# A change to a kernel

A Trainium2 kernel in Tile. Each change is traced through the code before it is run; then its result is given, and at the end why.

## The inputs

From the reference program:

~~~python
D_MODEL = 1024
BATCH = 1
SEQ = 256
DEPTH = 2
N_EVEN = (DEPTH + 1) // 2
N_ODD = DEPTH // 2
A_QK_DIM = 64
A_V_DIM = 2 * A_QK_DIM
A_WIDTH = D_MODEL // 2
A_HEADS = A_WIDTH // A_V_DIM
ROPE_DIM = A_QK_DIM // 4
ROPE_THETA = 500000.0
Q_BLOCK = 128
B_WIDTH = D_MODEL // 2
B_HEADS = 8
B_HEAD_DIM = B_WIDTH // B_HEADS
CONV_WIDTH = 4
LRU_C = 8.0
IN_WIDTH = 3 * A_WIDTH + 2 * B_WIDTH
POOL_WINDOWS = (2, 4, 8, 16)
POOL_GROUPS = len(POOL_WINDOWS)
POOL_GROUP_DIM = D_MODEL // POOL_GROUPS
FFN_DIM = 2816
N_EXPERTS = 8
TOP_K = 2
EXPERT_DIM = 3584
NORM_EPS = 1e-6
SUBLN_EPS = 1e-5
DEPTH_2 = 1
GRID_W = 64
CTX_LEN = 256
CHUNK = 64
F_TINY = 1e-30
DN_HEADS = 4
DN_DK = 128
DN_DV = 128
DN_QK = DN_HEADS * DN_DK
DN_V = DN_HEADS * DN_DV
CONV_K = 3
HG_HEADS = 4
HG_DK = 128
HG_DV = 128
HG_K = HG_HEADS * HG_DK
HG_V = HG_HEADS * HG_DV
N_GROUPS = 4
EXPERTS_PER_GROUP = 8
N_EXPERTS_2 = N_GROUPS * EXPERTS_PER_GROUP
TOP_K_IN_GROUP = 2
D_EXPERT = D_MODEL // 2
MOE_BLOCK = 128
def setup_inputs(seed=0):
    out = dict(first_inputs(seed))
    for name, value in second_inputs(seed + 1).items():
        if name != "x":
            out[name + "_2"] = value
    return out
def setup_inputs(seed=0):
    import zlib
    import numpy as np
    out = dict(_drawn_inputs(seed))
    spreads = {}
    factors = {'rg_ba': 8.0,
     'rg_bx': 8.0,
     'ctx_2': 4.888,
     'c_ctx_2': 8.0,
     'b_ada_2': 3.017,
     'g_mix_2': 8.0,
     'g_ffn_2': 5.401,
     'g_final_2': 7.408,
     'dn_norm_g_2': 8.0,
     'hg_norm_g_2': 8.0,
     'b_router_grp_2': 8.0,
     'b_router_exp_2': 35.772}
    for name, (base, spread) in spreads.items():
        noise = np.random.default_rng([zlib.crc32(name.encode()), seed]).standard_normal(out[name].shape)
        drawn = base * np.exp(spread * noise) if base else spread * noise
        out[name] = jnp.asarray(drawn.astype(out[name].dtype))
    for name, factor in factors.items():
        out[name] = (out[name] * factor).astype(out[name].dtype)
    return out
~~~

## The kernel

This version passes the check below. Parts that the changes do not touch are left out, as marked.

~~~python
import math
from itertools import chain, islice
from contextlib import ExitStack, contextmanager, nullcontext
import numpy as np
import concourse.bass as bass
import concourse.tile as tile
from concourse import mybir
F32 = mybir.dt.float32
F32R = mybir.dt.float32r
BF16 = mybir.dt.bfloat16
I32 = mybir.dt.int32
U32 = mybir.dt.uint32
# ... lines 13 to 16 left out
PSUM = bass.MemoryType.PSUM
# ... lines 18 to 44 left out
def pack_params(I):
    rows = np.zeros((256, 128), np.float32)
    for n, k in COLS:
        rows[COFF[n]:COFF[n] + k] = np.asarray(I[n]).reshape(k, 128)
    brow = np.concatenate([np.asarray(I[n]).reshape(-1) for n, _ in BROWS])
    return {"colrows": rows, "brow": np.ascontiguousarray(brow)}
# ... lines 51 to 79 left out
    slots = np.concatenate([np.arange(64)] + [np.arange(64, 96)] * 4 + [np.arange(64)])[None, :]
# ... lines 81 to 100 left out
    live, due = True, 0.0
# ... lines 102 to 116 left out
def share(main, side, n, cost):
    live, due = True, 0.0
    for _ in main:
        due += n
        while live and due > 0:
            c = cost()
            live = next(side, side) is not side
            due -= 1 + cost() - c
        yield
    if live:
        yield from side
# ... lines 128 to 130 left out
    def tile(self, shape, dt, name=None, tag=None, bufs=None):
        tag, bufs = self.tags.get(name, (tag or name, bufs))
        return self.p.tile(shape, dt, name=name, tag=tag, bufs=bufs)
class Kern:
    def __init__(self, tc, A):
        self.tc, self.nc, self.A = tc, tc.nc, A
        self.ring, self.turn = [], 0
        self.rows = 0
# ... lines 139 to 145 left out
    def pool(self, name, bufs=1, space=None, side=None, tags=None):
        kw = {} if space is None else {"space": space}
        if side:
            kw["side"] = side
        with self.tc.tile_pool(name=name, bufs=bufs, reuse_waits="tile", **kw) as p:
            yield TagPool(p, tags or {})
    def ps(self, tag):
        bufs, = [b for t, b in self.ps_tags if t == tag]
        return self.psp.tile([128, 512], F32, name="ps_" + tag, tag=tag, bufs=bufs)
    def turn_to(self, more=(), without=(), front=()):
        t = self.turn % len(self.ring) if self.ring else 0
        ring = [z for z in self.ring[t:] + self.ring[:t] if z not in without]
        self.ring, self.turn = [*front, *ring, *more], 0
    @contextmanager
    def slots_w(self, name, n):
        with self.pool(name, side="right") as p:
            new = [(p, f"{name}{j}") for j in range(n)]
            self.turn_to(new)
            yield
            self.turn_to(without=new)
    def setup(self):
# ... lines 167 to 174 left out
        rows = c.tile([128, 2, 128], F32, name="rows")
        nc.sync.dma_start(rows, A["colrows"].rearrange("(j p) f -> p j f", p=128))
# ... lines 177 to 192 left out
        with self.pool("ps0", space=PSUM) as pp:
            p = pp.tile([128, 512], F32, name="pcols")
            for j in range(2):
                nc.tensor.transpose(p[:, 128 * j:128 * j + 128], rows[:, j], self.ident)
# ... lines 197 to 248 left out
    def wslot(self):
        pool, tag = self.ring[self.turn % len(self.ring)]
        self.turn += 1
        return pool.tile([128, 2048], F32, name="w", tag=tag)
    def wload(self, src, slot=None):
        w = self.wslot() if slot is None else slot
# ... lines 255 to 271 left out
    def mm(self, out, l, r, start, stop):
        self.rows += int(np.prod(r.shape[1:])) * (4 if r.dtype == F32 else 1)
        return self.nc.tensor.matmul(out, lhsT=l, rhs=r, start=start, stop=stop, skip_group_check=True)
    def proj_tok(self, sp, w, ncol, xh, xl, accs, k0, nk, first, last):
        w = w.rearrange("p k f -> p (k f)")
        per = 1024 // ncol
        for kp in range(0, nk, per):
            m = min(per, nk - kp)
            hi, lo = self.split(sp, w[:, kp * ncol:(kp + m) * ncol], m * ncol)
            for t in range(2):
                s = slice(t * 128, t * 128 + 128)
                for kk in range(m):
                    k = kp + kk
                    a, b = hi[:, kk * ncol:(kk + 1) * ncol], lo[:, kk * ncol:(kk + 1) * ncol]
                    st, en = first and k == 0, last and k == nk - 1
# ... lines 287 to 369 left out
    def mixer(self):
# ... lines 371 to 377 left out
        mp = self.mix
        if True:
# ... lines 380 to 384 left out
            yield from self.to_T(xn, xh, xl, self.col("ln_mix_even", 0, 8), ("mm", "acc"))
# ... lines 386 to 400 left out
            def xgb():
                for j, nm in ((3, "xb"), (4, "gb")):
                    accs = [self.ps("acc"), self.ps("acc")]
                    for c2 in range(2):
                        w = self.wload(wi[:, :, j * 512 + 256 * c2:j * 512 + 256 * c2 + 256])
                        yield from self.proj_T(mp, w, 2, xh, xl, accs[c2:])
                    rec.send((nm, accs))
            def qkv():
                for j, nm in ((0, "q"), (1, "k"), (2, "v")):
                    accs = [self.ps("acc"), self.ps("acc")]
                    for kh in range(2):
                        w = self.wload(wi[:, 4 * kh:4 * kh + 4, j * 512:(j + 1) * 512])
                        yield from self.proj_tok(mp, w, 512, xh, xl, accs, 4 * kh, 4, kh == 0, kh == 1)
# ... lines 414 to 422 left out
            yield from xgb()
            yield from weave(qkv(), rec, 4)
# ... lines 425 to 429 left out
            for f in range(2):
                accs = [self.ps("acc"), self.ps("acc")]
                for k in (4, 0):
                    w = self.wload(wo[:, k:k + 4, f * 512:f * 512 + 512])
                    yield from self.proj_tok(mp, w, 512, ch, cl, accs, k, 4, k == 4, k == 0)
# ... lines 435 to 440 left out
            for t in range(2):
                last = nc.vector.tensor_scalar(self.dg[:, t], self.ident, self.rms(p1, ss, t), None, op0=ALU.mult)
            self.hold = sq, last
# ... lines 444 to 449 left out
    def proj_tok2(self, sp, w, nk, xh, xl, accs, k0, first, last):
        for k in range(nk):
            hi, lo = self.split(sp, w[:, k])
            for t in range(2):
                s = slice(t * 128, t * 128 + 128)
                st, en = first and k == 0, last and k == nk - 1
# ... lines 456 to 579 left out
    def attention(self, mp, ch, cl):
# ... lines 581 to 641 left out
        yield from pipeline([unit(hd) for hd in range(4)], 2)
    def ffn(self):
# ... lines 644 to 648 left out
        wd = A["ffn_wd"].rearrange("b (k p) f -> p (b k) f", p=128)
# ... lines 650 to 656 left out
        F = 2816
        with self.pool("ffn") as fp:
            groups = [(f, min(512, F - f)) for f in range(0, F, 512)]
            pend = None
            def up(f0, n):
# ... lines 662 to 665 left out
                for c2 in range(len(pg)):
                    g = self.wload(wg[:, :, f0 + 256 * c2:f0 + 256 * c2 + 256])
                    yield from self.proj_T(fp, g, 2, xh, xl, pg[c2:])
# ... lines 669 to 673 left out
                for c2 in range(len(pu)):
                    u = self.wload(wu[:, :, f0 + 256 * c2:f0 + 256 * c2 + 256])
                    yield from self.proj_T(fp, u, 2, xh, xl, pu[c2:])
# ... lines 677 to 683 left out
            def down(hh, hl, c0, nch):
                for c in range(0, nch, 2):
                    w = self.wload(wd[:, c0 + c:c0 + c + 2])
                    yield from self.proj_tok2(fp, w, 2, hh, hl, accs, c, c0 + c == 0, c0 + c + 2 == F // 128)
            for gi, (f0, n) in enumerate(groups):
                yield from up(f0, n)
                cur = self._h
                if pend:
                    yield from down(*pend)
                pend = cur
            yield from down(*pend)
        self.residual(accs)
    def poolmix(self):
# ... lines 697 to 700 left out
        with self.pool("pmx") as pp:
# ... lines 702 to 729 left out
            E = self.E1
# ... lines 731 to 872 left out
    def dn_pair(self, pool, ts, kT, qT, beta, g, tag, fine=False):
# ... lines 874 to 879 left out
        for d in range(2):
# ... lines 881 to 897 left out
            E = pool.tile([128, 4, 128], F32, name="dn_E", bufs=2)
# ... lines 899 to 941 left out
        F = pool.tile([128, 8, 128], F32, name="dn_F")
# ... lines 943 to 980 left out
    def dn_step(self, pool, R, d, t, kT, ktok, vtok, beta, s, s_new, o, first, last, tag, fine=False):
# ... lines 982 to 1006 left out
        if o is not None:
            for h in range(4):
                self.mm(hs(o, h), R["at"][:, h], vn[:, h], first and h == 0, last and s is None)
                if s is not None:
                    self.mm(hs(o, h), R["qs"][:, h], s[:, h], False, last)
# ... lines 1012 to 1054 left out
    def context(self, tag="misc"):
# ... lines 1056 to 1059 left out
        with self.pool("cx", tags=self.CX) as cp:
# ... lines 1061 to 1072 left out
            yield from self.to_T_mod(cp, ct, xh, xl, gain, self.modT[:, 0:8, 1], tag)
# ... lines 1074 to 1096 left out
            for n in range(2):
                ts = (n, 1 - n)
                yield from self.dn_pair(cp, ts, kT, None, beta, g, tag, True)
                R = self._pre
                for d in range(2):
                    s = self.dnS[:, d]
                    yield from self.dn_step(cp, R[d], d, ts[d], kT, ktok, vtok, beta, s if n else None, s, None, False,
# ... lines 1104 to 1138 left out
    def x_one(self, pool):
# ... lines 1140 to 1153 left out
        m1, m2 = m[:, 0], m[:, 1]
        nc.vector.tensor_scalar(m1, m1, 1e-6, None, op0=ALU.add)
        nc.vector.scalar_tensor_tensor(m2, m1, 1e-6, m2, op0=ALU.mult, op1=ALU.add)
# ... lines 1157 to 1159 left out
        for t in range(2):
            last = nc.vector.tensor_scalar(dg[:, t], self.ident, r[:, 1, t:t + 1], None, op0=ALU.mult)
        self.hold = sq, last
# ... lines 1163 to 1190 left out
    def mixer2(self, some, more):
# ... lines 1192 to 1196 left out
        with self.pool("hx") as hp:
            x, r, dg = self.x_one(hp)
            yield from self.to_T_mod(hp, [x[:, t] for t in range(2)], xh, xl, gain, self.modT[:, 0:8, 0], "pj", dg)
# ... lines 1200 to 1209 left out
        with self.pool("hg", tags=self.HG) as gp, self.pool("dn", tags=self.DN) as dp:
            yield from self.dn_proj(dp, p2, xh, xl)
            yield from weave(self.dn_chain(dp, odn), self.hg_main(gp, p2, xh, xl, ohg), 1)
            yield from fill
            self.router2(p2)
        more.enter_context(self.slots_w("wq", 3))
        with self.pool("post") as op:
            yield from self.merge(op, p2, xh, xl, odn, ohg, "pj")
# ... lines 1218 to 1247 left out
    def dn_chain(self, dp, odn):
# ... lines 1249 to 1251 left out
        for n in range(2):
            ts = (n, 1 - n)
            yield from self.dn_pair(dp, ts, kT, qT, beta, g, "dn")
            R = self._pre
            for d in range(2):
# ... lines 1257 to 1259 left out
                yield from self.dn_step(dp, R[d], d, t, kT, ktok, vtok, beta, s[d], sn, o, True, True, "dn")
# ... lines 1261 to 1365 left out
    def merge_pre(self, p2, xh, xl):
# ... lines 1367 to 1377 left out
        yield from self.gate_half(p2, xh, xl, self.sg0, 0)
    def merge(self, op, sp, xh, xl, odn, ohg, tag):
# ... lines 1380 to 1397 left out
        yield from self.gate_half(sp, xh, xl, sg1, 1)
# ... lines 1399 to 1404 left out
        for c2 in range(4):
            c = slice(2 * c2, 2 * c2 + 2)
            m, m2 = (fl(mrg[:, j:j + 2]) for j in (c2 % 2 * 4, c2 % 2 * 4 + 2))
            for b, dst in ((0, m), (1, m2)):
# ... lines 1409 to 1412 left out
            nc.vector.tensor_tensor(m, m, m2, op=ALU.add)
# ... lines 1414 to 1420 left out
        for f in range(2):
            accs = [self.ps(("dn", "hg")[f]) for _ in range(2)]
            for kh in range(2):
                w = self.wload(wo[:, 4 * kh:4 * kh + 4, f * 512:f * 512 + 512])
                yield from self.proj_tok(sp, w, 512, mh, ml, accs, 4 * kh, 4, kh == 0, kh == 1)
            fs = slice(f * 512, f * 512 + 512)
            for t in range(2):
                tmp = y2[:, t]
                nc.vector.tensor_tensor(tmp, accs[t], mr[:, fs], op=ALU.mult)
                nc.vector.tensor_tensor(self.h[:, t, fs], self.h[:, t, fs], tmp, op=ALU.add)
                nc.scalar.activation(sg1[:, 2 * t:2 * t + 2].rearrange("p a b -> p (a b)"), self.h[:, t, fs], AF.Square,
                                     accum_out=ss[:, t, f:f + 1])
            for k in range(4 * f, 4 * f + 4, 2):
                p = self.ps("pj")
                for kk in range(2):
                    for t in range(2):
                        nc.tensor.transpose(p[:, kk * 256 + t * 128:kk * 256 + t * 128 + 128],
                                            self.h[:, t, (k + kk) * 128:(k + kk) * 128 + 128], self.ident)
                dst = hT[:, k:k + 2].rearrange("p k t -> p (k t)")
                if k % 4:
                    nc.scalar.copy(dst, p)
                else:
                    nc.vector.tensor_copy(dst, p)
                for kk in range(2):
                    for t in range(2):
                        self.mm(pl[:, t * n:t * n + n], hT[:, k + kk, t * 128:t * 128 + 128], self.rw2[:, k + kk],
                                t == 0 and k + kk == 0, k + kk == 7)
            yield
        s2 = sp.tile([128, 2], F32, name="r2_s2")
        nc.vector.tensor_tensor(s2, ss[:, :, 0], ss[:, :, 1], op=ALU.add)
        r = self.rstd(sp, s2, D, 1e-6, w=2)
        self.rn = self.cst.tile([128, 2], F32, name="m2_r")
        nc.gpsimd.tensor_copy(self.rn, r)
        self.lg = self.cst.tile([128, 2, n], F32, name="m2_lg")
        for t in range(2):
            nc.vector.scalar_tensor_tensor(self.lg[:, t], pl[:, t * n:t * n + n], r[:, t:t + 1], self.cb2, op0=ALU.mult,
                                           op1=ALU.add)
    def router2(self, pool):
        nc, A = self.nc, self.A
        n = 36
        self.gain2 = self.mod_gain(self.col("g_ffn_2", 0, 8), 4, 0, "m2_g")
        bias = self.modT[:, 24:32, 0]
        rw = self.rw2 = pool.tile([128, 8, n], F32, name="rw2")
        for nm, c0, c1 in (("w_router_grp_2", 0, 4), ("w_router_exp_2", 4, 36)):
            nc.gpsimd.dma_start(rw[:, :, c0:c1], A[nm].rearrange("l (k p) e -> p (l k) e", p=128))
        cb = self.cb2 = pool.tile([128, n], F32, name="cb2")
        p = self.ps("hg")
        for k in range(8):
            self.mm(p[:, :n], bias[:, k:k + 1].to_broadcast([128, 128]), rw[:, k], k == 0, k == 7)
        o = BOFF["b_router_grp_2"]
        nc.vector.tensor_tensor(cb, p[:, :n], self.brow[:, o:o + n], op=ALU.add)
        nc.gpsimd.tensor_tensor(rw, rw, self.gain2[:, :, None].to_broadcast([128, 8, n]), op=ALU.mult)
    E1, CAP1, F1 = 8, 96, 3584
    EARLY = 40
    def moe1(self, some, more):
        nc, A = self.nc, self.A
        E, CAP = self.E1, self.CAP1
        mp = self.m1
        comb = mp.tile([128, 2, E], F32, name="comb")
        pos = mp.tile([128, 2, E], F32, name="pos")
        cnt = mp.tile([128, E], I32, name="cnt")
        groups = [(0, 1), (1, 3), (4, 4)]
        tiles = [mp.tile([128, 8, n * CAP], F32, name=f"xg{e}") for e, n in groups]
        xg = [x[:, :, j * CAP:(j + 1) * CAP] for x, (e, n) in zip(tiles, groups) for j in range(n)]
        g8 = self.col("ln_ffn_odd", 0, 8)
        with self.pool("m1e", tags={"yh0": ("msg", 2), "yh1": ("msg", 2)}) as ep:
            slots = ep.tile([128, 256], F32, name="slots")
            nc.gpsimd.dma_start(slots, A["slots"])
            dead = [(mp, "xg1")]
            experts = self.moe1_experts(ep, xg, comb, pos, cnt, slots, dead)
            with self.pool("m1r") as rp:
                yield from self.route1(rp, tiles, groups, comb, pos, cnt, islice(experts, self.EARLY))
            more.close()
# ... lines 1494 to 1500 stand in the diff
    def route1(self, rp, tiles, groups, comb, pos, cnt, experts):
        nc, A = self.nc, self.A
        E, CAP = self.E1, self.CAP1
        g8 = self.col("ln_ffn_odd", 0, 8)
        h, r = self.h, self.rn
        xnh = rp.tile([128, 2, D], F32R, name="m1xh")
        xnl = rp.tile([128, 2, D], F32R, name="m1xl")
        for t in range(2):
            nc.scalar.activation(xnh[:, t], h[:, t], AF.Copy, scale=r[:, t:t + 1])
        def rest(t, s):
            return nc.vector.scalar_tensor_tensor(xnl[:, t, s], h[:, t, s], r[:, t:t + 1], xnh[:, t, s].bitcast(F32),
                                                  op0=ALU.mult, op1=ALU.subtract)
        def pick(i, late=lambda: 0):
            e, n = groups[i]
            Sm = rp.tile([128, 2, 4 * CAP], F32R, name="m1S", bufs=1)[:, :, :n * CAP]
            self.picks(Sm, pos, e, n, CAP)
            late()
            yield from self.gather(xnh, xnl, Sm, 0, n * CAP, tiles[i], g8, None)
        def late():
            for f in range(2):
                self.after(rest(1, slice(f * 512, f * 512 + 512)), self.last_dve)
        rest(0, slice(0, D))
        ohs, sel = self.top2(rp, self.lg, E)
        self.slots(rp, sel, pos, cnt, E)
        first = pick(0, late)
        for _ in range(3):
            next(first)
        mx = self._mx
        gt = rp.tile([128, 2, 2], F32, name="m1gt")
        d = rp.tile([128, 2], F32, name="m1d")
        nc.vector.tensor_tensor(d, mx[:, :, 1], mx[:, :, 0], op=ALU.subtract)
        nc.scalar.activation(d, d, AF.Exp)
        nc.vector.tensor_scalar(gt[:, :, 0], d, 1.0, None, op0=ALU.add)
        nc.vector.reciprocal(gt[:, :, 0], gt[:, :, 0])
        nc.vector.tensor_tensor(gt[:, :, 1], gt[:, :, 0], d, op=ALU.mult)
        self.gates(rp, ohs, gt, comb, E)
        for z, x in zip(self.xn_dram, (xnh, xnl)):
            nc.gpsimd.dma_start(z, x.bitcast(F32))
        yield from weave(islice(experts, 5), first, 1)
        yield from weave(experts, chain(pick(1), pick(2)), 0.5)
    def moe1_experts(self, mp, xg, comb, pos, cnt, slots, dead):
        nc, A = self.nc, self.A
        CAP = self.CAP1
        wg, wu, wd = A["moe_wg"], A["moe_wu"], A["moe_wd"]
        for e in range(self.E1):
            if e == 4:
                self.turn_to(dead)
            x = xg[e]
            held = nc.tensor.value_load(cnt[0:1, e:e + 1], min_val=0, max_val=256)
            sd = mp.tile([128, 2, 256], F32, name="sd", bufs=1)
            sT = mp.tile([128, 2, 256], F32R, name="sT", bufs=1)
            for tc in range(2):
                nc.vector.tensor_scalar(sd[:, tc], slots, pos[:, tc, e:e + 1], None, op0=ALU.is_equal)
            hT = [mp.tile([128, 7, 128], F32, name=f"hT{t}", bufs=1) for t in range(3)]
            for ab, (c0, w) in enumerate(((0, 512), (2048, 384))):
                pg = [[self.ps("gu") for _ in range(2)] for _ in range(3)]
                for m in range(2):
                    nc.vector.memset(pg[2][m][:, :w], 0.0)
                for k in range(8):
                    wt = [self.wload(z[0, e, k * 128:k * 128 + 128, c0:c0 + 4 * w]) for z in (wg, wu)]
                    for m in range(2):
                        for c in range(4):
                            a = self.mm(pg[c // 2][m][64 * (c % 2):64 * (c % 2) + 64, :w], x[:, k, 0:64],
                                        wt[m][:, c * w:c * w + w], k == 0, k == 7)
                    with self.tc.If(held > 64):
                        for m in range(2):
                            for c in range(4):
                                b = self.mm(pg[2][m][32 * c:32 * c + 32, :w], x[:, k, 64:96],
                                            wt[m][:, c * w:c * w + w], False, False)
                                if m == c == 0:
                                    self.after(b, a)
# ... lines 1572 to 1594 left out
            for j in range(7):
                c0, w, jj = (0, 512, j) if j < 4 else (2048, 384, j - 4)
                src = wd[0, e, c0:c0 + 4 * w].rearrange("(c f) d -> f c d", c=4)[jj * 128:jj * 128 + 128]
# ... lines 1598 to 1623 left out
                    self.mm(p, l, yh[half], True, False)
                    self.mm(p, l, yl[half], False, True)
                    dst = self.h[:, tc, half * 512:half * 512 + 512]
                    nc.vector.scalar_tensor_tensor(dst, p, comb[:, tc, e:e + 1], dst, op0=ALU.mult, op1=ALU.add)
            yield
    E2, CAP2, F2 = 32, 64, 512
    def moe2(self):
        nc, A = self.nc, self.A
        E, CAP = self.E2, self.CAP2
        mp = self.m2
        comb = mp.tile([128, 2, E], F32, name="comb2")
        pos = mp.tile([128, 2, E], F32, name="pos2")
        cnt = mp.tile([128, E], I32, name="cnt2")
        xnh = mp.tile([128, 2, D], F32R, name="m2xh")
        xnl = mp.tile([128, 2, D], F32R, name="m2xl")
        facc = mp.tile([128, 2, D], F32, name="facc")
        gain = self.gain2
        bias = self.modT[:, 24:32, 0]
        self.turn_to(front=[(self.st, "states"), *((self.p2x, z) for z in ("s_z", "x2h", "x2l", "sgate0"))])
        with self.pool("m2r") as rp:
            h, r, lg = self.h, self.rn, self.lg
            for t in range(2):
                nc.scalar.activation(xnh[:, t], h[:, t], AF.Copy, scale=r[:, t:t + 1])
            def rest(t, s):
                return nc.vector.scalar_tensor_tensor(xnl[:, t, s], h[:, t, s], r[:, t:t + 1], xnh[:, t, s].bitcast(F32),
                                                      op0=ALU.mult, op1=ALU.subtract)
            rest(0, slice(0, D))
            gl = rp.tile([128, 2, 8], F32, name="m2gl")
            nc.vector.memset(gl, NEG)
            nc.vector.tensor_copy(gl[:, :, 0:4], lg[:, :, 0:4])
            gm = rp.tile([128, 2, 8], F32, name="m2gm")
            gi = rp.tile([128, 2, 8], U32, name="m2gi")
            for t in range(2):
                nc.vector.max(gm[:, t], gl[:, t])
                nc.vector.max_index(gi[:, t], gm[:, t], gl[:, t])
            gif = rp.tile([128, 2, 1], F32, name="m2gf")
            nc.vector.tensor_copy(gif, gi[:, :, 0:1])
            pen = rp.tile([128, 2, 4], F32, name="m2pen")
            nc.vector.tensor_tensor(pen, self.K["iota"][:, None, :4].to_broadcast([128, 2, 4]),
                                    gif.to_broadcast([128, 2, 4]), op=ALU.is_equal)
            nc.vector.tensor_scalar(pen, pen, -1.0, -NEG, op0=ALU.add, op1=ALU.mult)
            dx = rp.tile([128, 2, 4], F32, name="m2dx")
            nc.vector.tensor_tensor(dx, lg[:, :, 0:4], gm[:, :, 0:1].to_broadcast([128, 2, 4]), op=ALU.subtract)
            nc.scalar.activation(dx, dx, AF.Exp)
            gp = rp.tile([128, 2], F32, name="m2gp")
            nc.vector.tensor_reduce(gp, dx, axis=AX.X, op=ALU.add)
            nc.vector.reciprocal(gp, gp)
            le = rp.tile([128, 2, E], F32, name="m2le")
            for t in range(2):
                nc.vector.tensor_tensor(le[:, t].rearrange("p (g e) -> p g e", g=4),
                                        lg[:, t, 4:36].rearrange("p (g e) -> p g e", g=4),
                                        pen[:, t, :, None].to_broadcast([128, 4, 8]), op=ALU.add)
            ohs, sel = self.top2(rp, le, E)
            self.slots(rp, sel, pos, cnt, E)
            S0 = mp.tile([128, 2, 2 * CAP], F32R, name="m2S0")
            self.picks(S0, pos, 0, 2, CAP)
            for f in range(2):
                self.after(rest(1, slice(f * 512, f * 512 + 512)), self.last_dve)
            mx = self._mx
            gt = rp.tile([128, 2, 2], F32, name="m2gt")
            d = rp.tile([128, 2], F32, name="m2d")
            nc.vector.tensor_tensor(d, mx[:, :, 1], mx[:, :, 0], op=ALU.subtract)
            nc.scalar.activation(d, d, AF.Exp)
            nc.vector.tensor_scalar(gt[:, :, 0], d, 1.0, None, op0=ALU.add)
            nc.vector.reciprocal(gt[:, :, 0], gt[:, :, 0])
            nc.vector.tensor_tensor(gt[:, :, 0], gt[:, :, 0], gp, op=ALU.mult)
            nc.vector.tensor_tensor(gt[:, :, 1], gt[:, :, 0], d, op=ALU.mult)
            self.gates(rp, ohs, gt, comb, E)
            yield
        nc.gpsimd.memset(facc, 0.0)
        with self.pool("m2e") as ep:
            yield from self.moe2_experts(ep, S0, xnh, xnl, gain, bias, comb, pos, cnt, facc)
# ... lines 1696 to 1702 stand in the diff
            pg = self.ps("gu")
            for m, w in enumerate((wg, wu)):
                for k in range(8):
                    next(feed, None)
                    for c in range(2):
                        self.mm(pg[64 * c:64 * c + 64, m * 256:m * 256 + 256], x[:, k],
                                w[k // 4][:, k % 4, c * 256:c * 256 + 256], m == 0 and k == 0, k == 7)
                yield
            sg = mp.tile([128, 256], F32, name="sg2", bufs=2)
            nc.scalar.activation(sg, pg[:, :256], AF.Silu)
            nc.vector.tensor_tensor(sg, pg[:, 256:512], sg, op=ALU.mult)
            return sg
        def second(e, sg):
            z = A["w_exp_down_2"][0, e].rearrange("(j p) d -> p j d", p=128)
            late = e >= E - 2
            if e < E - 1:
                wd = [w[:, j] for w in halves(z, 2) for j in range(2)]
            else:
                w = self.wload(z[:, 0:2])
                wd = [w[:, 0], w[:, 1], *(self.wload(z[:, j:j + 1])[:, 0] for j in (2, 3))]
            p = self.ps("misc")
            for b in range(2):
                nc.tensor.transpose(p[:, b * 128:b * 128 + 128], sg[:, b * 128:b * 128 + 128], self.ident)
            hT = mp.tile([128, 2, 128], F32, name="hT2", bufs=2)
            nc.scalar.copy(hT.rearrange("p b f -> p (b f)"), p[:, :256])
            sd = mp.tile([128, 2, 2, CAP], F32, name="sd2", bufs=2)
            for tc in range(2):
                io = self.K["iota"][:, None, :CAP].to_broadcast([128, 2, CAP])
                if late:
                    nc.vector.tensor_scalar(sd[:, tc], io, pos[:, tc, e:e + 1], comb[:, tc, e:e + 1], op0=ALU.is_equal,
                                            op1=ALU.mult)
                else:
                    nc.vector.tensor_scalar(sd[:, tc], io, pos[:, tc, e:e + 1], None, op0=ALU.is_equal)
            p = self.ps("misc")
            for tc in range(2):
                nc.tensor.transpose(p[:, tc * 128:tc * 128 + 128], sd[:, tc].rearrange("p a s -> p (a s)"), self.ident)
            sT = mp.tile([128, 256], F32 if late else F32R, name="sT2", bufs=2)
            nc.scalar.copy(sT, p[:, :256])
            yield
            py = self.ps("py")
            for j in range(4):
                c, b = divmod(j, 2)
                for half in range(2):
                    self.mm(py[64 * half:64 * half + 64], hT[:, b, 64 * c:64 * c + 64],
                            wd[j][:, half * 512:half * 512 + 512], j == 0, j == 3)
            if late:
                y = mp.tile([128, 512], F32, name="yh2", bufs=2)
                nc.vector.tensor_tensor(y, py, m5h, op=ALU.mult)
                yield
                for tc in range(2):
                    for half in range(2):
                        r = slice(64 * half, 64 * half + 64)
                        self.mm(accs[tc][half], sT[r, tc * 128:tc * 128 + 128], y[r], e == E - 2, e == E - 1)
                        if e == E - 1:
                            s = slice(half * 512, half * 512 + 512)
                            dst = self.h[:, tc, s]
                            nc.vector.tensor_tensor(dst, accs[tc][half], dst, op=ALU.add)
                            nc.scalar.activation(facc[:, tc, s], dst, AF.Square, accum_out=ss[:, tc, half:half + 1])
                    if e == E - 1:
                        finish(tc)
                yield True
                return
            yh = mp.tile([128, 512], F32R, name="yh2", bufs=2)
            yl = mp.tile([128, 512], F32R, name="yl2", bufs=2)
            nc.scalar.copy(yh, py)
            nc.vector.tensor_tensor(yl, py, yh.bitcast(F32), op=ALU.subtract)
            yield
            for tc in range(2):
                for half in range(2):
                    p = self.ps("misc")
                    r = slice(64 * half, 64 * half + 64)
                    l = sT[r, tc * 128:tc * 128 + 128]
                    self.mm(p, l, yh[r], True, False)
                    self.mm(p, l, yl[r], False, True)
                    s = slice(half * 512, half * 512 + 512)
                    dst = facc[:, tc, s]
                    nc.vector.scalar_tensor_tensor(dst, p, comb[:, tc, e:e + 1], dst, op0=ALU.mult, op1=ALU.add)
            yield True
        out = A["out"].rearrange("b (t p) d -> p (b t) d", p=128)
        def finish(t):
            s1 = mp.tile([128, 1], F32, name="f_s1", bufs=2)
            nc.vector.tensor_tensor(s1, ss[:, t, 0:1], ss[:, t, 1:2], op=ALU.add)
            r = self.rstd(mp, s1, D, 1e-6)
            for half in range(2):
                s = slice(half * 512, half * 512 + 512)
                nc.vector.scalar_tensor_tensor(self.h[:, t, s], self.h[:, t, s], r, gf[:, s], op0=ALU.mult, op1=ALU.mult)
                (nc.sync if half else nc.scalar).dma_start(out[:, t, s], self.h[:, t, s])
        live = []
        def pipe(e, x, feed=iter(())):
            f = first(e, x, feed) if e < E else iter(())
            while True:
                try:
                    next(f)
                except StopIteration as r:
                    if r.value is not None:
                        live.append(second(e, r.value))
                        return
                    if not live:
                        return
                for g in live[::-1]:
                    if next(g, 0):
                        live.remove(g)
                if e == E - 1 and len(live) == 1 and not done:
                    turnover()
                yield
        done = []
        def turnover():
            done.append(1)
            self.overflow("ov2", cnt, E, CAP, self.F2, A["w_exp_gate_2"], A["w_exp_up_2"], A["w_exp_down_2"], comb, pos,
                          gain, bias, facc)
            for t in range(2):
                nc.vector.tensor_tensor(facc[:, t], facc[:, t], m5, op=ALU.mult)
                nc.vector.tensor_tensor(self.h[:, t], self.h[:, t], facc[:, t], op=ALU.add)
        for e in range(E):
            if e in groups:
# ... lines 1818 to 1833 stand in the diff
                m5h = mp.tile([128, 512], F32, name="m5h")
                for half in range(2):
                    r = slice(64 * half, 64 * half + 64)
                    nc.scalar.copy(m5h[r], m5[r, half * 512:half * 512 + 512])
                ss = mp.tile([128, 2, 2], F32, name="f_ss", bufs=1)
        next(live[1])
        next(live[1])
        yield
        accs = [[self.ps("misc") for half in range(2)] for tc in range(2)]
        next(live[0])
        yield from live[1]
    def overflow(self, tag, cnt, E, cap, F, wg, wu, wd, comb, pos, gain, bias, dst):
        nc, tc = self.nc, self.tc
        with self.pool(tag) as op:
            m = op.tile([128, 1], I32, name=tag + "mx")
            nc.vector.tensor_reduce(m, cnt, axis=AX.X, op=ALU.max)
            r = nc.values_load(m[0:1, 0:1], min_val=0, max_val=S)
            wov = op.tile([128, 2, E], F32, name=tag + "wv")
            gu, dh = self.wslot(), self.wslot()
            xn = gu.rearrange("p (t d) -> p t d", t=2)
            xT = self.wslot().rearrange("p (k t) -> p k t", k=8)
            gt, ut = (gu[:, 1024 * j:1024 * j + 1024].rearrange("p (k f) -> p k f", k=8) for j in range(2))
            dt, hh = dh[:, :D], dh[:, D:D + 256]
            with tc.If(r > cap):
                nc.vector.scalar_tensor_tensor(wov, pos, float(cap), comb, op0=ALU.is_ge, op1=ALU.mult)
                if dst is not self.h:
                    for t in range(2):
                        nc.vector.tensor_scalar(xn[:, t], self.h[:, t], self.rn[:, t:t + 1], None, op0=ALU.mult)
                else:
                    nc.gpsimd.dma_start(xn, self.xn_dram[0])
                    lo = xT.rearrange("p k t -> p (k t)").rearrange("p (t d) -> p t d", t=2)
                    nc.gpsimd.dma_start(lo, self.xn_dram[1])
                    nc.vector.tensor_tensor(xn, xn, lo, op=ALU.add)
                for k in range(8):
                    p = self.ps("misc")
                    for t in range(2):
                        nc.tensor.transpose(p[:, t * 128:t * 128 + 128], xn[:, t, k * 128:k * 128 + 128], self.ident)
                    if bias is None:
                        nc.vector.tensor_scalar(xT[:, k], p[:, :256], gain[:, k:k + 1], None, op0=ALU.mult)
                    else:
                        nc.vector.tensor_scalar(xT[:, k], p[:, :256], gain[:, k:k + 1], bias[:, k:k + 1],
                                                op0=ALU.mult, op1=ALU.add)
                with tc.For_i(0, E, 1) as e:
                    with tc.For_i(0, F, 128) as f:
                        for z, w in ((gt, wg), (ut, wu)):
                            src = w[:, bass.ds(e, 1), :, bass.ds(f, 128)].rearrange("b e (k p) f -> p (b e k) f", p=128)
                            nc.gpsimd.dma_start(z, src)
                        nc.gpsimd.dma_start(dt, wd[:, bass.ds(e, 1), bass.ds(f, 128), :].rearrange("b e p d -> p (b e d)"))
                        p = self.ps("misc")
                        for m_, z in enumerate((gt, ut)):
                            for k in range(8):
                                self.mm(p[:, m_ * 256:m_ * 256 + 256], z[:, k], xT[:, k], m_ == 0 and k == 0, k == 7)
                        nc.scalar.activation(hh, p[:, :256], AF.Silu)
                        nc.vector.tensor_tensor(hh, p[:, 256:512], hh, op=ALU.mult)
                        for t in range(2):
                            for half in range(2):
                                q = self.ps("misc")
                                self.mm(q, hh[:, t * 128:t * 128 + 128], dt[:, half * 512:half * 512 + 512], True, True)
                                d = dst[:, t, half * 512:half * 512 + 512]
                                nc.vector.scalar_tensor_tensor(d, q, wov[:, t, bass.ds(e, 1)], d, op0=ALU.mult, op1=ALU.add)
    def top2(self, rp, lg, n):
        nc = self.nc
        mx = rp.tile([128, 2, 8], F32, name="t2mx")
        ix = rp.tile([128, 2, 8], U32, name="t2ix")
        ixf = rp.tile([128, 2, 2], F32, name="t2if")
        for t in range(2):
            nc.vector.max(mx[:, t], lg[:, t])
            nc.vector.max_index(ix[:, t], mx[:, t], lg[:, t])
        nc.vector.tensor_copy(ixf, ix[:, :, 0:2])
        oh = []
        for j in range(2):
            o = rp.tile([128, 2, n], F32, name=f"t2oh{j}")
# ... lines 1906 to 1921 left out
        st, on = self.bf[:, 3], self.bf[:, 4]
        self.mm(pr[:, 0:n], st, sel[:, 0], True, True)
        self.mm(pr[:, n:2 * n], on, sel[:, 0], False, False)
        self.mm(pr[:, n:2 * n], st, sel[:, 1], False, True)
        self.mm(pr[:, 2 * n:3 * n], on, sel[:, 0], False, False)
        self.mm(pr[:, 2 * n:3 * n], on, sel[:, 1], False, True)
        for t in range(2):
            nc.vector.scalar_tensor_tensor(pos[:, t], pr[:, t * n:t * n + n], 1.0, sel[:, t], op0=ALU.add, op1=ALU.mult)
        self.last_dve = nc.vector.tensor_scalar(pos, pos, -1.0, None, op0=ALU.add)
        nc.vector.tensor_copy(cnt, pr[:, 2 * n:3 * n])
    def picks(self, Sm, pos, e, n, cap):
        io = self.K["iota"][:, None, :cap].to_broadcast([128, n, cap])
        for t in range(2):
            self.last_dve = self.nc.vector.tensor_tensor(
                Sm[:, t].rearrange("p (e s) -> p e s", e=n), io, pos[:, t, e:e + n, None].to_broadcast([128, n, cap]),
                op=ALU.is_equal)
    def gather(self, xnh, xnl, Sm, c0, n, xg, gain, bias):
        nc = self.nc
        for k in range(8):
            p = self.ps("misc")
            s = slice(k * 128, k * 128 + 128)
            for t in range(2):
                self.mm(p[:, :n], xnh[:, t, s], Sm[:, t, c0:c0 + n], t == 0, False)
                self.mm(p[:, :n], xnl[:, t, s], Sm[:, t, c0:c0 + n], False, t == 1)
            g = gain[:, k:k + 1]
            if bias is None:
                if k % 2:
                    nc.scalar.activation(xg[:, k], p[:, :n], AF.Copy, scale=g)
                else:
                    nc.vector.tensor_scalar(xg[:, k], p[:, :n], g, None, op0=ALU.mult)
            else:
                b = bias[:, k:k + 1]
                if k % 2:
                    nc.scalar.activation(xg[:, k], p[:, :n], AF.Identity, scale=g, bias=b)
                else:
                    nc.vector.tensor_scalar(xg[:, k], p[:, :n], g, b, op0=ALU.mult, op1=ALU.add)
            yield
def pipeline(gens, depth):
    gens = list(gens)
    live = []
    while gens or live:
        if gens and len(live) < depth:
            live.append(gens.pop(0))
        for g in list(live):
            try:
                next(g)
            except StopIteration:
                live.remove(g)
        yield
def body(tc, A):
    k = Kern(tc, A)
    with k.es, tc.tile_pool(name="dr", bufs=1, space=bass.MemoryType.DRAM) as dr, k.slots_w("w", 4):
        k.setup()
        k.xn_dram = [dr.tile([128, 2, D], F32, name=f"xnd{j}") for j in range(2)]
        k.nsplit = 2
        some, more = ExitStack(), ExitStack()
        some.enter_context(k.slots_w("wa", 3))
        with k.pool("p1") as k.p1, k.pool("p1b") as k.p1b, k.pool("psa", space=PSUM) as psa:
            k.psa = psa.tile([128, 512], F32, name="ps_ada")
            with k.pool("psp0", space=PSUM) as k.psp, k.pool("mix") as k.mix:
                k.ps_tags = [("acc", 3), ("mm", 4)]
                run(k.mixer())
            more.enter_context(k.slots_w("wx", 5))
            with k.pool("psp1", space=PSUM) as k.psp, k.pool("p1c") as k.p1c:
                k.ps_tags = [("acc", 4), ("mm", 3)]
                run(k.to_T(k.h, k.xh, k.xl, k.col("ln_ffn_even", 0, 8), scale=k.dg))
                run(weave(k.ffn(), k.ada_rest, 0.15))
                more.enter_context(k.slots_w("wz", 1))
                run(k.poolmix())
        with k.pool("st") as k.st:
            with k.pool("psp2", space=PSUM) as k.psp, k.pool("m1") as k.m1:
                k.ps_tags = [("gu", 6), ("misc", 2)]
                run(k.moe1(some, more))
            with k.pool("p2x") as k.p2x:
# ... lines 1996 to 2002 stand in the diff
        "router_w", "moe_wg", "moe_wu", "moe_wd", "final_g", "ctx_2", "w_ada_2", "b_ada_2", "g_final_2", "w_in_2",
        "w_br_dn_2", "w_br_hg_2", "w_out_2", "w_router_grp_2", "w_router_exp_2", "w_exp_gate_2", "w_exp_up_2",
        "w_exp_down_2"]
def kernel(**inputs):
    import concourse.bacc as bacc
    from concourse.bass_utils import run_bass_kernel_spmd
    arrays = {n: np.ascontiguousarray(inputs[n]) for n in USED}
    arrays.update(pack_params(inputs))
    c0, c1, cx = shape_consts()
    for j, c in enumerate((c0, c1)):
        arrays[f"consts{j}"] = np.ascontiguousarray(np.concatenate(list(c.values()), 1), dtype=np.float32)
    arrays.update(cx)
    arrays["bands"] = pool_bands()
    nc = bacc.Bacc("TRN2", target_bir_lowering=False, num_devices=1)
    A = {n: nc.dram_tensor("in_" + n, a.shape, mybir.dt.from_np(a.dtype), kind="ExternalInput").ap()
         for n, a in arrays.items()}
    A["const_layout"] = [[(n, v.shape[1]) for n, v in c.items()] for c in (c0, c1)]
    A["out"] = nc.dram_tensor("out_0", (1, S, D), F32, kind="ExternalOutput").ap()
    with tile.TileContext(nc) as tc:
        body(tc, A)
    r = run_bass_kernel_spmd(nc, [{"in_" + n: a for n, a in arrays.items()}], core_ids=[0])
    return r.results[0]["out_0"]
~~~

## The check

Each version is built for the chip and then run in the instruction-level simulator with its race detector on. The run must end, and the outputs must be finite and agree with the reference within bounds. A version can fail by a data race, a semaphore race, a deadlock, NaN or inf, wrong values, a read of memory that it has not written, or a refusal by the build. The simulator fills memory that was never written with NaN and refuses most reads of bytes that still belong to an earlier tile. Tile gives a tile its slot at its first write; tiles of one tag take their slots in the order in which the code first writes them, while other ready work may be reordered; a deadlock over slots is found when the kernel is built.

## Change 1, to the kernel above

~~~diff
--- before.py
+++ after.py
@@ -1494,7 +1494,7 @@
             some.enter_context(self.slots_w("wb", 1))
             self.spill = lambda: self.overflow(
                 "ov1", cnt, E, CAP, self.F1, A["moe_wg"], A["moe_wu"], A["moe_wd"], comb, pos, g8, None, self.h)
-            yield from share(experts, self.context(), 1.2, lambda: self.rows / 2400)
+            yield from share(experts, self.context(), 1.22, lambda: self.rows / 2400)
             self.turn_to(without=dead)
             self.fg = self.wslot()[:, :D]
             nc.sync.dma_start(self.fg, A["final_g"].partition_broadcast(128))
@@ -1696,7 +1696,7 @@
     def moe2_experts(self, mp, S0, xnh, xnl, gain, bias, comb, pos, cnt, facc):
         nc, A = self.nc, self.A
         E, CAP = self.E2, self.CAP2
-        groups = {0: 2, 2: 2, **{e: 4 for e in range(4, E, 4)}}
+        groups = {e: 2 for e in range(0, E, 2)}
         halves = lambda z, n: [self.wload(z[:, n * i:n * i + n]) for i in range(2)]
         def first(e, x, feed):
             wg, wu = (halves(A[z][0, e].rearrange("(k p) f -> p k f", p=128), 4) for z in ("w_exp_gate_2", "w_exp_up_2"))
@@ -1818,16 +1818,18 @@
                 e0, n = e, groups[e]
                 Sm = S0
                 if e:
-                    Sm = mp.tile([128, 2, 4 * CAP], F32R, name="m2S", bufs=1)[:, :, :n * CAP]
+                    Sm = mp.tile([128, 2, 2 * CAP], F32R, name="m2S", bufs=1)[:, :, :n * CAP]
                     self.picks(Sm, pos, e, n, CAP)
-                xg = mp.tile([128, 8, 4 * CAP], F32, name="m2xg", bufs=2)[:, :, :n * CAP]
+                xg = mp.tile([128, 8, 2 * CAP], F32, name="m2xg", bufs=2)[:, :, :n * CAP]
                 feed = self.gather(xnh, xnl, Sm, 0, n * CAP, xg, gain, bias)
                 for _ in range(3 if e == 0 else 8):
                     next(feed)
                 yield
             yield from pipe(e, xg[:, :, (e - e0) * CAP:(e - e0 + 1) * CAP], feed)
             if e == E - 4:
-                last = mp.tile([128, 8, 4 * CAP], F32, name="m2xg", bufs=2).rearrange("p k (a c) -> p (k a c)", a=1)
+                slot = self.ring[self.turn % len(self.ring)]
+                last = self.wslot()
+                self.turn_to(without=[slot])
                 m5, gf = last[:, :D], last[:, D:]
                 nc.gpsimd.dma_start(gf, A["g_final_2"].partition_broadcast(128))
                 self.mod_row(5, m5, "misc")
@@ -1996,7 +1998,7 @@
                 with k.pool("psp3", space=PSUM) as k.psp, k.pool("p2") as k.p2:
                     k.ps_tags = [("pj", 3), ("dn", 3), ("hg", 2)]
                     run(k.mixer2(some, more))
-                with more, k.slots_w("wd", 3), k.pool("psp4", space=PSUM) as k.psp, k.pool("m2") as k.m2:
+                with more, k.slots_w("wd", 4), k.pool("psp4", space=PSUM) as k.psp, k.pool("m2") as k.m2:
                     k.ps_tags = [("gu", 2), ("py", 2), ("misc", 4)]
                     run(k.moe2())
 USED = ["x", "w_in_even", "rg_wa", "rg_wx", "w_out_even", "ffn_wg", "ffn_wu", "ffn_wd", "pool_w", "pool_scale",
~~~

### Trace

1. The diff, in order.
   - moe1: the `share` ratio goes from 1.2 to 1.22. This alters only where `context()` steps fall between expert steps.
   - moe2 `groups`: {0:2, 2:2, 4:4, ...} becomes {0, 2, ..., 30}, each of 2.
   - `m2S` (1 buffer) and `m2xg` (2 buffers) halve in the free dimension.
   - `last` (holding `m5` and `gf`) moves from an `m2xg` buffer to a weight slot, which then leaves the ring.
   - Pool `wd` goes from 3 slots to 4.

2. Ratio 1.22. `due += n` followed by `while live and due > 0` steps the side generator until its debt is paid. `yield from side` finishes what is left after the experts. Side work is therefore neither lost nor repeated, and it only moves by some yields. Could a moved step deadlock over the two `misc` banks or the ring? That would need a tile held across a yield by one generator with the other claiming the same tag. Parts of both bodies are left out. The printed tail of an expert uses `p` from matmul to accumulate before its `yield`, and `self.turn_to(dead)` acts on a ring that is read through `wslot` at call time. After the loop `self.turn_to(without=dead)` still follows both. The printed lines show no dependence on the exact ratio; the unseen lines carry a small residue.

3. Group loop, first trips.
   - e=0: `n=2`, `Sm = S0`, declared `[128, 2, 2 * CAP]`, so 128 columns. `xg` is [128, 8, 128]. Three gather steps run here and the other five come from `next(feed, None)` inside `first`.
   - There `next(feed, None)` precedes the matmuls of each k: at k=0 it makes gather step 3, at k=4 step 7. Column k is thus always written in code before `x[:, k]` is read.
   - e=1: `e0` is still 0, the slice is 64:128, and the feed is exhausted, so the default is returned.
   - e=2: `m2S` [128, 2, 128] is filled by `picks(Sm, pos, 2, 2, 64)`. The rearrange `(e s)` with e=2 gives 2x64, matching `io`. The eight `next(feed)` calls cover k=0..7, each ending at its yield, so no StopIteration escapes.

4. Middle trip and last trip.
   - e=16: `picks` takes `pos[:, t, 16:18]`, gather writes 128 columns from a 128-column PSUM slice, and `xg[:, :, 64:128]` serves e=17.
   - e=30: `pos[:, t, 30:32]` ends exactly at E=32, and e=31 uses columns 64:128.
   - Every expert is covered once, and `:n * CAP` equals the full declared width, so nothing is out of bounds or unwritten.

5. Can the buffers lock? `m2S` has one buffer. Its earlier readers are the previous group's gather matmuls, all coded before the new `picks`. `m2xg` has two. Group 4 takes group 0's buffer, whose readers are `first(0)` and `first(1)`, both complete before e=2. Group 30 reuses group 26's, read by `first(26)` and `first(27)`, which end before 28. The old `last` claimed one of these buffers for the rest of the kernel; no claim remains on the tag, so both rotate freely.

6. `slot = self.ring[self.turn % len(self.ring)]` uses the same expression as `wslot`, so it names the very slot that `last = self.wslot()` takes. `turn_to(without=[slot])` rotates the ring to begin after that slot and drops it. No later `wload` or `overflow` can claim the tag while `m5` and `gf` live. `wslot` returns [128, 2048] F32, so `[:, :D]` and `[:, D:]` are 1024 columns each, as before. The DMA writes `gf` and `mod_row` is handed `m5`, as formerly (its body is left out). Both come before the copies into `m5h`.

7. Could `last` wait on a weight tile whose reader comes later in code? Each `pipe` trip steps `first` twice and returns on the third `next`. At the end of `pipe(28)`, second(27) has had two steps. Its `wd` was read in the `py` matmuls of step two. second(28) is only appended, so its loads are not yet made. All of `first(28)`'s four weight tiles have been read. Nothing outstanding follows the claim, so the slot frees and the question closes.

8. Ring after the removal. `wd` adds one slot and `last` takes one away, so the last three experts rotate over as many slots as formerly. In `turnover`, at round one of `pipe(31)`, two up-projection tiles and second(30)'s two `wd` tiles are unread, and `overflow` takes three more. From the printed pools, w 4, wd 4 and five fronts give 13 less one, with `wq` on top. Three more claims do not come round to an unread tile.

9. The end. second(30) multiplies `py` by `m5h`, written at e=28. `finish` reads `gf` from the retained slot. On leaving, `slots_w` calls `turn_to(without=new)`, which tolerates a missing entry because it only filters. The four `misc` accumulators are taken after the loop; the new gather at e=30 is evacuated per k before that, with no `misc` tile kept across its yields.

10. Space. `wd` adds 2048*4 = 8192 bytes per partition. `m2S` falls from 2048 to 1024, and `m2xg` from 2*8192 to 2*4096. The saving is 9216, so the `m2e` phase is 1024 bytes smaller. During `m2r` the saving is not yet in force, but that pool's printed tiles are a few hundred bytes each at most. The new `m2e` holds 8192 for `m2xg` and about 2048 per tag for `sg2`, `hT2`, `sd2`, `sT2`, plus 4096 each for `yh2` and `yl2`. The `m2r` phase is therefore below the `m2e` peak.

11. Hardware rules. Gather outputs are 128 fp32 columns inside one 512-column bank, within the PSUM limit given by the Trainium skill's page "PSUM — Partial Sum Buffer". GpSimd only issues an HBM-to-SBUF DMA for `gf`. Operand types of `m5` and `gf` stay F32, and the gather keeps its F32R operands. Slot reuse between weight readers on TensorE and the DMA write goes through the tile's release, so it is ordered.

12. Forecast. No fault follows from the printed lines. The riskiest new access is the long-lived `m5`/`gf` pair in a weight slot, closed by `self.turn_to(without=[slot])` together with the finished reads at the end of `pipe(28)`. What remains is the shifted interleave in moe1, partly unprinted. The version is expected to pass.

Verdict before the run: it passes the check (chance of passing: 89 in 100).

### Result

The version passed the check.

## Why change 1 passed

A near version deadlocked:

~~~text
DeadlockException: Deadlock detected!
Tile w_17825 (needed by I-17826, InstDMACopy from kernel.py::259) is waiting for a slot of tag 'wd0' of pool 'wd' (bufs=1); all of that tag's slots are held by w_17575.
If the tiles on a line above must be live at the same time, raise bufs= for their tag or give some of them another tag.
  line 2021, in kernel: with tile.TileContext(nc) as tc:
~~~

From that version to this one:

~~~diff
--- before.py
+++ after.py
@@ -1828,5 +1828,7 @@
             yield from pipe(e, xg[:, :, (e - e0) * CAP:(e - e0 + 1) * CAP], feed)
             if e == E - 4:
+                slot = self.ring[self.turn % len(self.ring)]
                 last = self.wslot()
+                self.turn_to(without=[slot])
                 m5, gf = last[:, :D], last[:, D:]
                 nc.gpsimd.dma_start(gf, A["g_final_2"].partition_broadcast(128))
~~~

The place most easily broken is the new home of `m5` and `gf`. `last = self.wslot()` takes an ordinary weight slot, and the copies into `m5h`, then `turnover` and `finish`, use the tile until the kernel's end, while the last experts keep drawing slots from the same ring. `slot = self.ring[self.turn % len(self.ring)]` is the expression `wslot` itself uses, so it names the slot about to be taken, and `self.turn_to(without=[slot])` drops it from the ring, which then starts after it. No later `wload` or `overflow` can ask for that tag.

The near version lacks just these two added lines. There the ring came round to the held slot: a weight DMA's tile `w_17825` waits for tag `wd0` of pool `wd`, with one buffer, held by `w_17575`. The message gives only the tile name, but 29*4 + 28*2 = 172 ring claims precede `last`, and on the printed ring of five fronts, `w` 4, `wq` 3 and `wd` 4, sixteen slots, the next claim falls on `wd0`, so `w_17575` is `last`. The cycle fits: `last` is freed only after `finish`, which follows the last experts' matmuls, and those need the waiting weight.

The deciding rule, one buffer per ring tag and a later claim waiting for the holder's release, is in the message and in `wslot`.

On a chip. No chip run of this version is shown, and a pass in the simulator leaves that open.

The trace in hindsight. The forecast was right, and step 6 decided it by matching `slot` to the `wslot` expression and naming the removal as what keeps later loads off the live tile.

Step 10's "about 2048 per tag for `sg2`, `hT2`, `sd2`, `sT2`" holds: `sd2` is 2*2*64*4 = 1024 bytes with two buffers, 2048, and so are the others. Its conclusion that `m2r` stays below the `m2e` peak rests on printed tiles only, while `top2` and `slots` are partly unprinted. The sum of 9216 saved against 8192 added recounts correctly.

Step 8 gave the ring as 13 less one with `wq` on top; the printed `slots_w("wq", 3)` makes that fifteen, which only adds room. The result settles step 2's doubt about the unprinted interleave under 1.22, for this build.

To carry over. When a tile that lives to the kernel's end is taken from a rotating ring of one-buffer tags, check that its slot leaves the ring before a later claim comes round to it, and that the slot removed is the one taken.
